# A change to a kernel

A Trainium2 kernel in Tile. Each change is traced through the code before it is run; then its result is given, and at the end why.

## The inputs

From the reference program:

~~~python
D_MODEL = 1024
BATCH = 1
SEQ = 512
DEPTH = 2
N_BRANCH = 4
BRANCH_W = D_MODEL // 2
N_GROUPS = 4
GROUP_W = BRANCH_W // N_GROUPS
POOL_WINDOWS = (2, 4, 8, 16)
CONV_K = 31
SHORT_K = 3
CHUNK = 128
N_PIECES = 12
N_BRANCH_COLS = N_PIECES * BRANCH_W
IN_COLS = N_BRANCH_COLS + N_BRANCH * D_MODEL
RMS_EPS = 1e-6
LN_EPS = 1e-5
kernel_name = "hybrid_gated_parallel_mixers"
_first_inputs = setup_inputs
_narrow_inputs = setup_inputs
_drawn_inputs = setup_inputs
def setup_inputs(seed: int = 0) -> dict:
    key = jax.random.key(seed)
    ks = jax.random.split(key, 20)
    f32 = jnp.float32
    nrm = lambda k, shape, scale: jax.random.normal(k, shape, f32) * scale
    return {
        "x": jax.random.normal(ks[0], (BATCH, SEQ, D_MODEL), f32),
        "norm_g": 1.0 + nrm(ks[1], (DEPTH, D_MODEL), 0.02),
        "w_in": nrm(ks[2], (DEPTH, D_MODEL, IN_COLS), D_MODEL ** -0.5),
        "pool_w": nrm(ks[3], (DEPTH, N_GROUPS, GROUP_W, GROUP_W), GROUP_W ** -0.5),
        "pool_scale": 1.0 + nrm(ks[4], (DEPTH, BRANCH_W), 0.02),
        "conv_w": nrm(ks[5], (DEPTH, CONV_K, BRANCH_W), CONV_K ** -0.5),
        "conv_b": nrm(ks[6], (DEPTH, BRANCH_W), 0.01),
        "conv_ln_g": 1.0 + nrm(ks[7], (DEPTH, BRANCH_W), 0.02),
        "conv_ln_b": nrm(ks[8], (DEPTH, BRANCH_W), 0.01),
        "sgu_ln_g": 1.0 + nrm(ks[9], (DEPTH, BRANCH_W), 0.02),
        "sgu_ln_b": nrm(ks[10], (DEPTH, BRANCH_W), 0.01),
        "sgu_w": nrm(ks[11], (DEPTH, N_GROUPS, CHUNK, CHUNK), CHUNK ** -0.5),
        "sgu_b": 1.0 + nrm(ks[12], (DEPTH, N_GROUPS, CHUNK), 0.01),
        "sc_w": nrm(ks[13], (DEPTH, SHORT_K, BRANCH_W), SHORT_K ** -0.5),
        "w_branch": nrm(ks[14], (DEPTH, N_BRANCH, BRANCH_W, D_MODEL), BRANCH_W ** -0.5),
        "w_o": nrm(ks[15], (DEPTH, D_MODEL, D_MODEL), D_MODEL ** -0.5),
        "final_g": 1.0 + nrm(ks[16], (D_MODEL,), 0.02),
    }
def setup_inputs(seed=0):
    import zlib
    import numpy as np
    out = dict(_first_inputs(seed))
    spreads = {}
    factors = {'pool_scale': 8.0,
     'conv_b': 8.0,
     'conv_ln_g': 8.0,
     'conv_ln_b': 8.0,
     'sgu_ln_g': 8.0,
     'sgu_ln_b': 8.0,
     'sgu_b': 8.0,
     'final_g': 2.865}
    for name, (base, spread) in spreads.items():
        noise = np.random.default_rng([zlib.crc32(name.encode()), seed]).standard_normal(out[name].shape)
        drawn = base * np.exp(spread * noise) if base else spread * noise
        out[name] = __import__('jax').numpy.asarray(drawn.astype(out[name].dtype))
    for name, factor in factors.items():
        out[name] = (out[name] * factor).astype(out[name].dtype)
    return out
def setup_inputs(seed=0):
    out = dict(_narrow_inputs(seed))
    wider = {'pool_scale': 4.27,
     'conv_ln_g': 5.14,
     'conv_ln_b': 10.63,
     'sgu_ln_g': 5.39,
     'sgu_ln_b': 10.87,
     'sgu_b': 7.45,
     'final_g': 3.22}
    for name, times in wider.items():
        mean = out[name].mean()
        out[name] = (mean + times * (out[name] - mean)).astype(out[name].dtype)
    return out
def setup_inputs(seed=0):
    import zlib
    import numpy as np
    out = dict(_drawn_inputs(seed))
    spreads = {}
    factors = {}
    for name, (base, spread) in spreads.items():
        noise = np.random.default_rng([zlib.crc32(name.encode()), seed]).standard_normal(out[name].shape)
        drawn = base * np.exp(spread * noise) if base else spread * noise
        out[name] = __import__('jax').numpy.asarray(drawn.astype(out[name].dtype))
    for name, factor in factors.items():
        out[name] = (out[name] * factor).astype(out[name].dtype)
    return out
~~~

## The kernel

This version passes the check below. Parts that the changes do not touch are left out, as marked.

~~~python
from contextlib import ExitStack
import concourse.bass as bass
import concourse.tile as tile
from concourse import mybir
from concourse.masks import make_identity
from concourse._compat import with_exitstack
F32 = mybir.dt.float32
F32R = mybir.dt.float32r
AF = mybir.ActivationFunctionType
ALU = mybir.AluOpType
P = 128
D = 1024
S = 512
DEPTH = 2
BW = 512
NB = 4
CONV_K = 31
SHORT_K = 3
WINDOWS = (2, 4, 8, 16)
NCOLS = 12 * BW
RMS_EPS = 1e-6
LN_EPS = 1e-5
KT = D // P
CT = BW // P
ST = S // P
R_CONV, R_CB, R_LG, R_LB, R_PS, R_SC, R_SB = 0, 31, 32, 33, 34, 35, 38
NR = 39
(P_X, P_GATE, C_A, C_B, C_GATE, G_U, G_V, G_GATE, S_B, S_C, S_X, S_GATE) = range(12)
RAW_BUFS = 9
W_BUFS = 5
LOOK = 4
LOOK_DMA = 5
WK = 19
RATE, RATE_FAST = 2.6, 0.7
START = ((2, 1), (4, 2), (4, 3))
@with_exitstack
def trunk(ctx, tc, x, norm_g, w_in, pool_w, pool_scale, conv_w, conv_b, conv_ln_g,
          conv_ln_b, sgu_ln_g, sgu_ln_b, sgu_w, sgu_b, sc_w, w_branch, w_o, final_g, out):
    nc = tc.nc
    mult, add, sub = ALU.mult, ALU.add, ALU.subtract
    const = ctx.enter_context(tc.tile_pool(name="const", bufs=1))
    rawp = ctx.enter_context(tc.tile_pool(name="rawp", bufs=RAW_BUFS))
    wp = ctx.enter_context(tc.tile_pool(name="wp", bufs=W_BUFS))
    hp = ctx.enter_context(tc.tile_pool(name="hp", bufs=1))
    zp = ctx.enter_context(tc.tile_pool(name="zp", bufs=1))
    accp = ctx.enter_context(tc.tile_pool(name="accp", bufs=2))
    wkp = ctx.enter_context(tc.tile_pool(name="wkp", bufs=WK))
    vecp = ctx.enter_context(tc.tile_pool(name="vecp", bufs=1))
    smp = ctx.enter_context(tc.tile_pool(name="smp", bufs=4))
    psp = ctx.enter_context(tc.tile_pool(name="psp", bufs=8, space=bass.MemoryType.PSUM))
    def psum():
        return psp.tile([P, 512], F32, name="ps", tag="ps")
    def wk(shape=(P, 512), dtype=F32, name="wk"):
        return wkp.tile(list(shape), dtype, name=name, tag="wk", padded_shape=[P, 544])
    def sg():
        return wk(name="sg")
    loads, items = [], []
    def load(src):
        loads.append(src)
        return len(loads) - 1
    def plain(src):
        i = load(src)
        items.append((i, i + 1, None, RATE))
    def fast(blocks):
# ... lines 65 to 68 left out
        d = [load(x) for x in b22]
        def by_dma(to, of):
            return lambda: nc.gpsimd.dma_start(out=raws[to], in_=raws[of], accum_op=add)
        def after_q5(h):
            def go():
                by_dma(e[h], d[h])()
                nc.vector.tensor_tensor(out=raws[a[h]], in0=raws[a[h]], in1=raws[d[h]], op=add)
            return go
# ... lines 77 to 84 left out
    QS = "1256374"
    for l in range(DEPTH):
        def rows256(src, c0, u):
            return src[u * 256:(u + 1) * 256, c0:c0 + 512]
        def win(c0, l=l):
            for u in range(KT // 2):
                plain(rows256(w_in[l], c0, u))
        def win_pair(c0, c1, l=l):
            fast([[rows256(w_in[l], c, 2 * j + h) for h in range(2)]
                  for j in range(2) for c in (c0, c1)])
        def merge_units(n, l=l):
            win_pair(NCOLS + n * D, NCOLS + n * D + 512)
            for c in range(2):
                for u in range(2):
                    plain(rows256(w_branch[l, n], c * 512, u))
        for p in (G_V, C_B, C_A):
            win(p * BW)
        win_pair(G_U * BW, G_GATE * BW)
        merge_units(2)
        for p in (P_GATE, P_X):
            win(p * BW)
        merge_units(0)
        for p in (S_X, S_C, S_B, S_GATE):
            win(p * BW)
        merge_units(3)
        win(C_GATE * BW)
        merge_units(1)
        for c in range(2):
            for u in range(KT // 2):
                plain(rows256(w_o[l], c * 512, u))
    raws, ready = {}, {}
    state = {"dma": 0, "prep": 0, "use": 0, "start": True, "credit": 0.0}
    background = []
    pending = []
    def later(n, fn):
        pending.append((state["use"] + n, fn))
    def pin(ins):
        if state["use"] == 0 and state["start"]:
            tc.keep_in_program_order(ins)
    def split(hi, lo, src):
        pin(nc.scalar.copy(out=hi, in_=src))
        pin(nc.vector.tensor_tensor(out=lo, in0=src, in1=hi.bitcast(F32), op=sub))
    def load_to(n):
        while state["dma"] < min(n, len(loads)):
            i = state["dma"]
            raw = rawp.tile([P, 2, 512], F32, name="raw", tag="raw")
            nc.sync.dma_start(out=raw, in_=loads[i].rearrange("(k p) c -> p k c", p=P))
            raws[i] = raw
            state["dma"] += 1
    def prep_to(n):
        while state["prep"] < min(n, len(items)):
# ... lines 136 to 138 left out
            hi = wp.tile([P, 2, 512], F32R, name="whi", tag="whi")
            lo = wp.tile([P, 2, 512], F32R, name="wlo", tag="wlo")
# ... lines 141 to 145 left out
    def unit():
# ... lines 147 to 158 left out
        return ready.pop(i)
    def mm3(ps, a, b, first, last, goes_on=False):
        (ah, al), (bh, bl) = a, b
        nc.tensor.matmul(ps, lhsT=ah, rhs=bh, start=first, stop=False, skip_group_check=goes_on)
        nc.tensor.matmul(ps, lhsT=ah, rhs=bl, start=False, stop=False, skip_group_check=goes_on)
        nc.tensor.matmul(ps, lhsT=al, rhs=bh, start=False, stop=last, skip_group_check=goes_on)
    def channel_major(act, n_units):
        ps = [psum() for _ in range(4)]
        for u in range(n_units):
            hi, lo = unit()
            for c in range(4):
                cs = slice(c * P, (c + 1) * P)
                for k in range(2):
                    kt = 2 * u + k
                    mm3(ps[c], (hi[:, k, cs], lo[:, k, cs]), act(kt),
                        kt == 0, kt == 2 * n_units - 1)
        return ps
    def seq_major(hT, s_outer):
        hH, hL = hT
        ps = [psum() for _ in range(ST)]
        us = [unit() for _ in range(KT // 2)] if s_outer else [None] * (KT // 2)
        def part(u, s):
            hi, lo = us[u]
            for k in range(2):
                kt = 2 * u + k
                mm3(ps[s], (hH[:, kt, s * P:(s + 1) * P], hL[:, kt, s * P:(s + 1) * P]),
                    (hi[:, k, :], lo[:, k, :]), kt == 0, kt == KT - 1)
        if s_outer:
            for s in range(ST):
                for u in range(KT // 2):
                    if u == 2 and s + 1 < ST:
                        s_outer[s]()
                    part(u, s)
        else:
            for u in range(KT // 2):
                us[u] = unit()
                for s in range(ST):
                    part(u, s)
        return ps
    def fast_product(hT, sT):
        (hH, hL), (sH, sL) = hT, sT
        def left(q, kt, s):
            if q in "124":
                j, i = {"1": (0, 0), "2": (1, 0), "4": (1, 1)}[q]
                cs = slice(i * 256 + s * P, i * 256 + (s + 1) * P)
                return hH[:, 4 * j + kt, cs], hL[:, 4 * j + kt, cs]
            n = "5673".index(q)
            cs = slice(s * P, (s + 1) * P)
            return sH[:, n, kt, cs], sL[:, n, kt, cs]
        def run(q, ps, first):
            for h in range(2):
                hi, lo = unit()
                for s in range(2):
                    for k in range(2):
                        mm3(ps[s], left(q, 2 * h + k, s), (hi[:, k, :], lo[:, k, :]),
                            first and h == 0 and k == 0, h == 1 and k == 1, not first)
        def kept_of(ps):
            t = [wk(name="part") for _ in range(2)]
            for s in range(2):
                nc.scalar.copy(out=t[s], in_=ps[s])
            return t
        x = [psum() for _ in range(2)]
        run("1", x, True)
        c11 = kept_of(x)
        y = [psum() for _ in range(2)]
        run("2", y, True)
        for s in range(2):
            nc.vector.tensor_tensor(out=c11[s], in0=y[s], in1=c11[s], op=add)
        yield "c11", c11
        v = [psum() for _ in range(2)]
        run("5", v, True)
        c22 = kept_of(v)
        run("6", x, False)
        c12 = kept_of(x)
        run("3", v, False)
        for s in range(2):
            nc.vector.tensor_tensor(out=c12[s], in0=v[s], in1=c12[s], op=sub)
        yield "c12", c12
        run("7", x, False)
        for s in range(2):
            nc.vector.tensor_tensor(out=c22[s], in0=c22[s], in1=x[s], op=sub)
        yield "c22", c22
        run("4", x, False)
        yield "c21", x
    ident = const.tile([P, P], F32, name="ident")
    make_identity(nc, ident)
    neghalf = const.tile([P, ST], F32, name="neghalf")
    nc.gpsimd.memset(neghalf, -0.5)
    inv_t = const.tile([P, 16], F32, name="inv_t")
    kept = const.tile([P, P], F32, name="kept")
    def late_constants():
        tc.keep_in_program_order(nc.gpsimd.memset(kept, 1.0))
        nc.gpsimd.affine_select(out=kept, in_=kept, compare_op=ALU.is_ge, fill=0.0, base=0,
                                pattern=[[-1, P]], channel_multiplier=1)
        for t in range(16):
            tc.keep_in_program_order(nc.gpsimd.memset(inv_t[:, t:t + 1], 1.0 / (t + 1)))
    inv_f = const.tile([P, P], F32, name="inv_f")
    nc.gpsimd.memset(inv_f, 1.0 / BW)
    inv_bw = const.tile([P, P], F32R, name="inv_bw")
    def rsqrt(o, v):
        nc.gpsimd.tensor_tensor(out=o, in0=v, in1=neghalf[:, :v.shape[1]], op=ALU.pow)
    def x_pair(i):
        tag = "zhi" if i == 0 else "zlo"
        return zp.tile([P, 2, D], F32, name="xs", tag=tag)
    def gain(src):
        g = vecp.tile([P, D], F32, name="gain", tag="gain")
        nc.sync.dma_start(out=g, in_=src[None, :].broadcast_to([P, D]))
        return [g[:, :512], g[:, 512:]]
    def inverse_rms(xs):
        junk = [wk(name="junk") for _ in range(2)]
        ss = smp.tile([P, 2], F32, name="ss", tag="ss")
        for h in range(2):
            pin(nc.scalar.activation(out=junk[h], in_=xs[:, h * 512:(h + 1) * 512],
                                     func=AF.Square, scale=1.0 / 32.0,
                                     accum_out=ss[:, h:h + 1]))
        ms = smp.tile([P, 1], F32, name="ms", tag="ms")
        pin(nc.vector.tensor_scalar(out=ms, in0=ss[:, 0:1], scalar1=ss[:, 1:2],
                                    scalar2=RMS_EPS, op0=add, op1=add))
        rstd = smp.tile([P, 1], F32, name="rstd", tag="rstd")
        rsqrt(rstd, ms)
        return rstd
    def scaled(xs, g):
        rstd = inverse_rms(xs)
        hs = [wk(name="hs") for _ in range(2)]
        for h in range(2):
            pin(nc.vector.scalar_tensor_tensor(out=hs[h], in0=xs[:, h * 512:(h + 1) * 512],
                                               scalar=rstd, in1=g[h], op0=mult, op1=mult))
        return hs
    def transposed(blocks, h, s, hT, kept=None):
        ps = psum()
        for k in range(4):
# ... lines 290 to 292 left out
        ps = ps.rearrange("p (k s) -> p k s", s=P)
        split(hT[0][:, 4 * h:4 * h + 4, cols], hT[1][:, 4 * h:4 * h + 4, cols], ps)
        if kept is not None:
            pin(nc.scalar.copy(out=kept[h][:, :, cols], in_=ps))
    def put_h(hs, s, hT):
        for h in range(2):
            transposed(hs[h], h, s, hT[:2], hT[2])
    def new_hT():
        return (hp.tile([P, KT, S], F32R, name="hhi", tag="hhi"),
                hp.tile([P, KT, S], F32R, name="hlo", tag="hlo"),
                [accp.tile([P, 4, S], F32, name="h32", tag="acc") for _ in range(2)])
    def left_sums(h32):
        sH = hp.tile([P, 4, 4, 256], F32R, name="shi", tag="shi")
        sL = hp.tile([P, 4, 4, 256], F32R, name="slo", tag="slo")
        a11, a21 = h32[0][:, :, :256], h32[0][:, :, 256:]
        a12, a22 = h32[1][:, :, :256], h32[1][:, :, 256:]
        def put(n, out, in0, in1, op):
            nc.vector.tensor_tensor(out=out, in0=in0, in1=in1, op=op)
            split(sH[:, n], sL[:, n], out)
        put(0, a22, a21, a22, sub)
        s1 = a22
        put(2, a21, a11, a21, sub)
        put(1, a11, s1, a11, sub)
        s2 = a11
        put(3, a12, a12, s2, add)
        return sH, sL
    x2d = x[0]
    out2d = out[0]
    x_mid = tc.dram_tile([S, D], F32, name="x_mid")
    xp = [x_pair(0), x_pair(1)]
    for h in range(2):
        cs = slice(h * 512, (h + 1) * 512)
        nc.sync.dma_start(out=xp[0][:, 0, cs], in_=x2d[:P, cs])
    g = gain(norm_g[0])
    for n, s in START:
# ... lines 328 to 330 left out
    hT = new_hT()
# ... lines 332 to 344 left out
        for r, n, src in ((R_CONV, CONV_K, conv_w[l]), (R_CB, 1, conv_b[l:l + 1]),
                          (R_LG, 1, conv_ln_g[l:l + 1]), (R_LB, 1, conv_ln_b[l:l + 1]),
                          (R_PS, 1, pool_scale[l:l + 1]), (R_SC, SHORT_K, sc_w[l]),
                          (R_SB, 1, sgu_b[l:l + 1].rearrange("o g t -> o (g t)"))):
            tc.keep_in_program_order(
                nc.gpsimd.dma_start(out=rows[b + r:b + r + n, :], in_=src))
    prm = const.tile([P, CT, DEPTH * NR], F32, name="prm")
    def load_params():
        nc.scalar.copy(out=inv_bw, in_=inv_f)
        for j in range(CT):
            ps = psum()
            nc.tensor.transpose(out=ps[:, :DEPTH * NR], in_=rows[:, j * P:(j + 1) * P],
                                identity=ident[:DEPTH * NR, :DEPTH * NR])
            nc.scalar.copy(out=prm[:, j, :], in_=ps[:, :DEPTH * NR])
    def load_layer(l):
        ln = vecp.tile([P, 2, BW], F32, name="ln", tag="gain")
        lng, lnb = ln[:, 0, :], ln[:, 1, :]
        nc.sync.dma_start(out=lng, in_=sgu_ln_g[l:l + 1, :].broadcast_to([P, BW]))
        nc.sync.dma_start(out=lnb, in_=sgu_ln_b[l:l + 1, :].broadcast_to([P, BW]))
        ws = wk(name="ws")
        nc.sync.dma_start(out=ws.rearrange("p (g s) -> p g s", s=P),
                          in_=sgu_w[l].rearrange("g t s -> t g s"))
        return lng, lnb, ws
    def load_pool(l):
        pw = wk(name="pw")
        nc.sync.dma_start(out=pw.rearrange("p (g d) -> p g d", d=P),
                          in_=pool_w[l].rearrange("g c d -> c g d"))
        return pw
    def pool_weights(pw):
        pwH, pwL = wk(dtype=F32R, name="pwH"), wk(dtype=F32R, name="pwL")
        split(pwH, pwL, pw)
        return pwH, pwL
    def mix_weights(ws):
        for gi in range(4):
            nc.vector.tensor_tensor(out=ws[:, gi * P:(gi + 1) * P],
                                    in0=ws[:, gi * P:(gi + 1) * P], in1=kept, op=mult)
        ps = psum()
        for gi in range(4):
            nc.tensor.transpose(out=ps[:, gi * P:(gi + 1) * P],
                                in_=ws[:, gi * P:(gi + 1) * P], identity=ident)
        wsH, wsL = wk(dtype=F32R, name="wsH"), wk(dtype=F32R, name="wsL")
        split(wsH, wsL, ps)
        return wsH, wsL
    def z_pair():
        return (zp.tile([P, 4, 512], F32R, name="zhi", tag="zhi"),
                zp.tile([P, 4, 512], F32R, name="zlo", tag="zlo"))
    def gated(ps):
        sig = sg()
        nc.scalar.activation(out=sig, in_=ps, func=AF.Sigmoid)
        t = wk(name="gate")
        nc.vector.tensor_tensor(out=t, in0=ps, in1=sig, op=mult)
        return t
    def layer_norm_rows(ps, dst):
        mv = smp.tile([P, ST, 2], F32, name="mv", tag="mv")
        for s in range(ST):
            st = smp.tile([P, 6], F32, name="st", tag="st")
            nc.vector.bn_stats(out=st, in_=ps[s])
            nc.vector.bn_aggr(out=mv[:, s, :], in_=st)
        ve = smp.tile([P, ST], F32, name="ve", tag="ve")
        nc.vector.tensor_scalar(out=ve, in0=mv[:, :, 1], scalar1=LN_EPS, scalar2=None, op0=add)
        rs = smp.tile([P, ST], F32, name="rs", tag="rs")
        rsqrt(rs, ve)
        for s in range(ST):
            nc.vector.tensor_scalar(out=dst[s], in0=ps[s], scalar1=mv[:, s, 0:1],
                                    scalar2=rs[:, s:s + 1], op0=sub, op1=mult)
    def first_half(xs, ps, square):
        ss = smp.tile([P, 3], F32, name="ss3", tag="ss3")
        nc.vector.tensor_tensor(out=xs[:, :512], in0=xs[:, :512], in1=ps, op=add)
        junk = wk(name="junk")
        nc.scalar.activation(out=junk, in_=xs[:, :512], func=AF.Square, scale=1.0 / 32.0,
                             accum_out=ss[:, 0:1])
        part = smp.tile([P, 1], F32, name="part", tag="part")
        nc.vector.tensor_scalar(out=part, in0=ss[:, 0:1], scalar1=RMS_EPS, scalar2=None, op0=add)
        return ss, part
    def second_half(xs, ps, firsts):
        own = tc.keep_in_program_order
        ss, part = firsts
# ... lines 422 to 427 left out
        ms = smp.tile([P, 1], F32, name="ms", tag="ms")
        own(nc.vector.tensor_scalar(out=ms, in0=ss[:, 1:2], scalar1=ss[:, 2:3], scalar2=part,
                                    op0=add, op1=add))
        rstd = smp.tile([P, 1], F32, name="rstd", tag="rstd")
        rsqrt(rstd, ms)
        return rstd
    def final_store(xs, xg, rstd, g, s):
        own = tc.keep_in_program_order
        o = [wk(name="o") for _ in range(2)]
        own(nc.scalar.activation(out=o[0], in_=xg, func=AF.Copy, scale=rstd))
        own(nc.vector.scalar_tensor_tensor(out=o[1], in0=xs[:, 512:], scalar=rstd, in1=g[1],
                                           op0=mult, op1=mult))
        for c in range(2):
            nc.sync.dma_start(out=out2d[s * P:(s + 1) * P, c * 512:(c + 1) * 512], in_=o[c])
    for l in range(DEPTH):
        hH, hL, h32 = hT
        acth = lambda kt, hH=hH, hL=hL: (hH[:, kt, :], hL[:, kt, :])
        def par(j, r, l=l):
            return prm[:, j, l * NR + r:l * NR + r + 1]
        lng, lnb, ws = load_layer(l)
        psv = seq_major(hT[:2], [lambda s=s: put_h(hss[s + 1], s + 1, hT) for s in range(ST - 1)])
        if l == 0:
            later(2, load_params)
        wsH, wsL = mix_weights(ws)
        vn = [wk(name="vn") for _ in range(ST)]
        layer_norm_rows(psv, vn)
        vH, vL = z_pair()
        for s in range(ST):
            nc.vector.tensor_tensor(out=vn[s], in0=vn[s], in1=lng, op=mult)
            nc.gpsimd.tensor_tensor(out=vn[s], in0=vn[s], in1=lnb, op=add)
            split(vH[:, s, :], vL[:, s, :], vn[s])
        sT = left_sums(h32)
        ps = channel_major(acth, KT // 2)
        sgb = [wk(name="sgb") for _ in range(CT)]
        for j in range(CT):
            nc.scalar.activation(out=sgb[j], in_=ps[j], func=AF.Sigmoid)
        ps = channel_major(acth, KT // 2)
        y_in, y = [], []
        for j in range(CT):
            t = wk((P, S + CONV_K - 1), name="y_in")
            nc.gpsimd.memset(t[:, :CONV_K - 1], 0.0)
            nc.vector.tensor_tensor(out=t[:, CONV_K - 1:], in0=ps[j], in1=sgb[j], op=mult)
            y_in.append(t)
        y = [wk(name="y") for _ in range(CT)]
        def tap(j, k, y=y, y_in=y_in, par=par):
            src = y_in[j][:, k:k + S]
            if k == 0:
                nc.vector.tensor_scalar(out=y[j], in0=src, scalar1=par(j, R_CONV),
                                        scalar2=par(j, R_CB), op0=mult, op1=add)
            else:
                nc.vector.scalar_tensor_tensor(out=y[j], in0=src, scalar=par(j, R_CONV + k),
                                               in1=y[j], op0=mult, op1=add)
        for j in range(CT):
            for k in range(CONV_K):
                background.append(lambda j=j, k=k: tap(j, k))
        sp = [wk(name="sp") for _ in range(ST)]
        u_sb = [None] * ST
        got = {}
        for name, c in fast_product(hT[:2], sT):
            got[name] = c
            if name not in ("c12", "c22"):
                continue
            for j in range(2):
                sig = sg()
                nc.scalar.activation(out=sig, in_=c[j], func=AF.Sigmoid)
                nc.vector.tensor_tensor(out=c[j], in0=c[j], in1=sig, op=mult)
        for j in range(2):
            for i, (u, g_) in enumerate((("c11", "c12"), ("c21", "c22"))):
                nc.vector.tensor_tensor(out=got[g_][j], in0=got[u][j], in1=got[g_][j], op=mult)
                u_sb[2 * i + j] = got[g_][j]
        z_sgu = []
        def sgu_mix(par=par, sp=sp, u_sb=u_sb, wsH=wsH, wsL=wsL, vH=vH, vL=vL):
            for gi in range(4):
                ps = psum()
                mm3(ps, (wsH[:, gi * P:(gi + 1) * P], wsL[:, gi * P:(gi + 1) * P]),
                    (vH[:, :, gi * P:(gi + 1) * P], vL[:, :, gi * P:(gi + 1) * P]), True, True)
                for s in range(ST):
                    nc.vector.scalar_tensor_tensor(
                        out=sp[s][:, gi * P:(gi + 1) * P], in0=ps[:, s * P:(s + 1) * P],
                        scalar=par(gi, R_SB), in1=u_sb[s][:, gi * P:(gi + 1) * P], op0=add, op1=mult)
        def sgu_out(sp=sp, z_sgu=z_sgu):
            z_sgu.extend(z_pair())
            for j in range(CT):
                ps = psum()
                for s in range(ST):
                    nc.tensor.transpose(out=ps[:, s * P:(s + 1) * P],
                                        in_=sp[s][:, j * P:(j + 1) * P], identity=ident)
                split(z_sgu[0][:, j, :], z_sgu[1][:, j, :], ps)
        later(3, sgu_mix)
        later(7, sgu_out)
        z_conv, cgate, wide_rs = [], [], []
        def conv_sum(y=y):
            t = [wk(name="ysum") for _ in range(2)]
            for i in range(2):
                nc.gpsimd.tensor_tensor(out=t[i], in0=y[2 * i], in1=y[2 * i + 1], op=add)
            nc.gpsimd.tensor_tensor(out=t[0], in0=t[0], in1=t[1], op=add)
            hi, lo = wk(dtype=F32R, name="chi"), wk(dtype=F32R, name="clo")
            split(hi, lo, t[0])
            later(3, lambda: conv_center((hi, lo)))
        def conv_center(halves, y=y):
# ... lines 528 to 534 left out
            for i, k in ((0, 1), (2, 3), (0, 2)):
                nc.gpsimd.tensor_tensor(out=sq[i], in0=sq[i], in1=sq[k], op=add)
            later(5, lambda: conv_var(sq[0]))
        def conv_var(sq, wide_rs=wide_rs):
            ps = psum()
            for b in range(ST):
                nc.tensor.matmul(ps[:, b:b + 1], lhsT=sq[:, b * P:(b + 1) * P],
                                 rhs=inv_f[:, 0:1], start=True, stop=True)
            ve = smp.tile([P, ST], F32, name="ve", tag="ve")
            nc.vector.tensor_scalar(out=ve, in0=ps[:, :ST], scalar1=LN_EPS, scalar2=None, op0=add)
            rs = smp.tile([P, ST], F32, name="rs", tag="rs")
            rsqrt(rs, ve)
            wide = wk(name="wide").rearrange("p (b s) -> p b s", s=P)
            nc.vector.tensor_copy(out=wide, in_=rs[:, :, None].broadcast_to([P, ST, P]))
            wide_rs.append(wide)
        def conv_out(y=y, cgate=cgate, par=par, z_conv=z_conv, wide_rs=wide_rs):
            wide = wide_rs[0]
            rs = psum()
# ... lines 553 to 556 left out
            for j in range(CT):
                nc.vector.tensor_tensor(out=y[j], in0=y[j], in1=rs, op=mult)
                sig = sg()
                nc.scalar.activation(out=sig, in_=y[j], func=AF.Sigmoid, scale=par(j, R_LG),
                                     bias=par(j, R_LB))
                nc.scalar.activation(out=y[j], in_=y[j], func=AF.Identity, scale=par(j, R_LG),
                                     bias=par(j, R_LB))
                nc.vector.tensor_tensor(out=y[j], in0=y[j], in1=sig, op=mult)
                nc.vector.tensor_tensor(out=y[j], in0=y[j], in1=cgate[j], op=mult)
                split(z_conv[0][:, j, :], z_conv[1][:, j, :], y[j])
        acc = []
        def merge(z, first, last, acc=acc, hT=hT, sT=sT):
            gates = [[None, None] for _ in range(ST)]
            for name, c in fast_product(hT[:2], sT):
                half, col = int(name[1]) - 1, int(name[2]) - 1
                for j in range(2):
                    to = c[j] if name != "c21" else sg()
                    nc.scalar.activation(out=to, in_=c[j], func=AF.Sigmoid)
                    gates[2 * half + j][col] = to
            if first:
                acc.extend(accp.tile([P, ST, 512], F32, name="acc", tag="acc") for _ in range(2))
            zH, zL = z
            for c in range(2):
                psb = [psum() for _ in range(ST)]
                for u in range(2):
                    hi, lo = unit()
                    for s in range(ST):
                        ss = slice(s * P, (s + 1) * P)
                        for k in range(2):
                            kt = 2 * u + k
                            mm3(psb[s], (zH[:, kt, ss], zL[:, kt, ss]),
                                (hi[:, k, :], lo[:, k, :]), kt == 0, kt == CT - 1)
                        if last and (c, u) == (1, 1):
                            transposed(acc[0][:, s, :], 0, s, mT)
                for s in range(ST):
                    a, g_ = acc[c][:, s, :], gates[s][c]
                    if first:
                        nc.vector.tensor_tensor(out=a, in0=psb[s], in1=g_, op=mult)
                    else:
                        nc.vector.tensor_tensor(out=g_, in0=psb[s], in1=g_, op=mult)
                        nc.vector.tensor_tensor(out=a, in0=a, in1=g_, op=add)
        merge(z_sgu, True, False)
        pw = load_pool(l)
        ps = channel_major(acth, KT // 2)
        pgate = [gated(ps[j]) for j in range(CT)]
        ps = channel_major(acth, KT // 2)
        z_pool = z_pair()
        for j, win_n in enumerate(WINDOWS):
            xt = wk((P, 16 + S), name="px")
            nc.gpsimd.memset(xt[:, :16], 0.0)
            nc.scalar.copy(out=xt[:, 16:], in_=ps[j])
            cur, w = xt, 1
            while w < win_n:
                lo = 16 - (win_n - 2 * w)
                nxt = wk((P, 16 + S), name="pw")
                nc.vector.tensor_tensor(out=nxt[:, lo:], in0=cur[:, lo:],
                                        in1=cur[:, lo - w:16 + S - w], op=add)
                cur, w = nxt, 2 * w
            pooled = wk(name="pooled")
            nc.vector.scalar_tensor_tensor(out=pooled, in0=cur[:, 16:], scalar=1.0 / win_n,
                                           in1=xt[:, 16:], op0=mult, op1=sub)
            e = win_n - 1
            head = smp.tile([P, 16], F32, name="head", tag="head")
            nc.vector.tensor_tensor(out=head[:, :e], in0=cur[:, 16:16 + e], in1=inv_t[:, :e],
                                    op=mult)
            nc.vector.tensor_tensor(out=pooled[:, :e], in0=head[:, :e], in1=xt[:, 16:16 + e],
                                    op=sub)
            if j == 0:
                pwH, pwL = pool_weights(pw)
            ph = wk(dtype=F32R, name="ph")
            pl = wk(dtype=F32R, name="pl")
            split(ph, pl, pooled)
            def mix(j=j, ph=ph, pl=pl, par=par, pgate=pgate, z_pool=z_pool, pwH=pwH, pwL=pwL):
                pm = psum()
                mm3(pm, (pwH[:, j * P:(j + 1) * P], pwL[:, j * P:(j + 1) * P]), (ph, pl),
                    True, True)
                zf = pgate[j]
                nc.vector.scalar_tensor_tensor(out=zf, in0=pm, scalar=par(j, R_PS), in1=zf,
                                               op0=mult, op1=mult)
                split(z_pool[0][:, j, :], z_pool[1][:, j, :], zf)
            later(6 + 2 * j, mix)
        merge(z_pool, False, False)
        ps = channel_major(acth, KT // 2)
        sx = []
        for j in range(CT):
            t = wk(name="sx")
            nc.scalar.copy(out=t, in_=ps[j])
            sx.append(t)
        ps = channel_major(acth, KT // 2)
        sacc = []
        for j in range(CT):
            t = wk((P, S + SHORT_K - 1), name="cx")
            nc.gpsimd.memset(t[:, :SHORT_K - 1], 0.0)
            nc.vector.tensor_tensor(out=t[:, SHORT_K - 1:], in0=ps[j], in1=sx[j], op=mult)
            a = wk(name="sacc")
            nc.vector.tensor_scalar(out=a, in0=t[:, :S], scalar1=par(j, R_SC), scalar2=None,
                                    op0=mult)
            for k in range(1, SHORT_K):
                nc.vector.scalar_tensor_tensor(out=a, in0=t[:, k:k + S], scalar=par(j, R_SC + k),
                                               in1=a, op0=mult, op1=add)
            sacc.append(a)
        ps = channel_major(acth, KT // 2)
        for j in range(CT):
            nc.vector.tensor_tensor(out=sacc[j], in0=sacc[j], in1=ps[j], op=mult)
        ps = channel_major(acth, KT // 2)
        z_sc = z_pair()
        for j in range(CT):
            t = gated(ps[j])
            nc.vector.tensor_tensor(out=t, in0=t, in1=sacc[j], op=mult)
            split(z_sc[0][:, j, :], z_sc[1][:, j, :], t)
        while background:
            background.pop(0)()
        later(2, conv_sum)
        merge(z_sc, False, False)
        ps = channel_major(acth, KT // 2)
        cgate.extend(gated(ps[j]) for j in range(CT))
        later(2, conv_out)
        mT = (hp.tile([P, KT, S], F32R, name="mhi", tag="shi"),
              hp.tile([P, KT, S], F32R, name="mlo", tag="slo"))
        merge(z_conv, False, True)
        xp = [x_pair(0), x_pair(1)]
        x_src = x2d if l == 0 else x_mid
# ... lines 679 to 682 left out
        def o_part(u, c, s, w):
            for k in range(2):
                kt = 2 * u + k
                ss = slice(s * P, (s + 1) * P)
                mm3(pso[s][c], (mT[0][:, kt, ss], mT[1][:, kt, ss]),
                    (w[0][:, k, :], w[1][:, k, :]), kt == 0, kt == KT - 1)
# ... lines 689 to 726 left out
_INS = ["x", "norm_g", "w_in", "pool_w", "pool_scale", "conv_w", "conv_b", "conv_ln_g",
        "conv_ln_b", "sgu_ln_g", "sgu_ln_b", "sgu_w", "sgu_b", "sc_w", "w_branch", "w_o",
        "final_g"]
def kernel(**inputs):
# ... lines 731 to 736 left out
    for name in _INS:
        a = np.ascontiguousarray(inputs[name])
        arrays[f"in_{name}"] = a
        args.append(nc.dram_tensor(f"in_{name}", a.shape, mybir.dt.from_np(a.dtype),
                                   kind="ExternalInput").ap())
    args.append(nc.dram_tensor("out_0", (1, S, D), F32, kind="ExternalOutput").ap())
# ... lines 743 to 747 left out
~~~

## The check

Each version is built for the chip and then run in the instruction-level simulator with its race detector on. The run must end, and the outputs must be finite and agree with the reference within bounds. A version can fail by a data race, a semaphore race, a deadlock, NaN or inf, wrong values, a read of memory that it has not written, or a refusal by the build. The simulator fills memory that was never written with NaN and refuses most reads of bytes that still belong to an earlier tile. Tile gives a tile its slot at its first write; tiles of one tag take their slots in the order in which the code first writes them, while other ready work may be reordered; a deadlock over slots is found when the kernel is built.

## Change 1, to the kernel above

~~~diff
--- before.py
+++ after.py
@@ -30,7 +30,7 @@
 W_BUFS = 5
 LOOK = 4
 LOOK_DMA = 5
-WK = 19
+WK = 16
 RATE, RATE_FAST = 2.6, 0.7
 START = ((2, 1), (4, 2), (4, 3))
 @with_exitstack
@@ -45,13 +45,14 @@
     zp = ctx.enter_context(tc.tile_pool(name="zp", bufs=1))
     accp = ctx.enter_context(tc.tile_pool(name="accp", bufs=2))
     wkp = ctx.enter_context(tc.tile_pool(name="wkp", bufs=WK))
+    yp = ctx.enter_context(tc.tile_pool(name="yp", bufs=1))
     vecp = ctx.enter_context(tc.tile_pool(name="vecp", bufs=1))
-    smp = ctx.enter_context(tc.tile_pool(name="smp", bufs=4))
+    smp = ctx.enter_context(tc.tile_pool(name="smp", bufs=3))
     psp = ctx.enter_context(tc.tile_pool(name="psp", bufs=8, space=bass.MemoryType.PSUM))
     def psum():
         return psp.tile([P, 512], F32, name="ps", tag="ps")
     def wk(shape=(P, 512), dtype=F32, name="wk"):
-        return wkp.tile(list(shape), dtype, name=name, tag="wk", padded_shape=[P, 544])
+        return wkp.tile(list(shape), dtype, name=name, tag="wk", padded_shape=[P, 528])
     def sg():
         return wk(name="sg")
     loads, items = [], []
@@ -97,15 +98,15 @@
             for c in range(2):
                 for u in range(2):
                     plain(rows256(w_branch[l, n], c * 512, u))
-        for p in (G_V, C_B, C_A):
-            win(p * BW)
+        win(G_V * BW)
+        win_pair(C_A * BW, C_B * BW)
         win_pair(G_U * BW, G_GATE * BW)
         merge_units(2)
-        for p in (P_GATE, P_X):
+        for p in (P_X, P_GATE):
             win(p * BW)
         merge_units(0)
-        for p in (S_X, S_C, S_B, S_GATE):
-            win(p * BW)
+        win_pair(S_C * BW, S_X * BW)
+        win_pair(S_B * BW, S_GATE * BW)
         merge_units(3)
         win(C_GATE * BW)
         merge_units(1)
@@ -259,7 +260,8 @@
         nc.gpsimd.tensor_tensor(out=o, in0=v, in1=neghalf[:, :v.shape[1]], op=ALU.pow)
     def x_pair(i):
         tag = "zhi" if i == 0 else "zlo"
-        return zp.tile([P, 2, D], F32, name="xs", tag=tag)
+        return zp.tile([P, 2, D], F32, name="xs", tag=tag,
+                       padded_shape=[P, 2, D + 4 if i == 0 else D])
     def gain(src):
         g = vecp.tile([P, D], F32, name="gain", tag="gain")
         nc.sync.dma_start(out=g, in_=src[None, :].broadcast_to([P, D]))
@@ -307,15 +309,39 @@
         a11, a21 = h32[0][:, :, :256], h32[0][:, :, 256:]
         a12, a22 = h32[1][:, :, :256], h32[1][:, :, 256:]
         def put(n, out, in0, in1, op):
-            nc.vector.tensor_tensor(out=out, in0=in0, in1=in1, op=op)
-            split(sH[:, n], sL[:, n], out)
-        put(0, a22, a21, a22, sub)
-        s1 = a22
-        put(2, a21, a11, a21, sub)
-        put(1, a11, s1, a11, sub)
-        s2 = a11
-        put(3, a12, a12, s2, add)
-        return sH, sL
+            def go():
+                nc.vector.tensor_tensor(out=out, in0=in0, in1=in1, op=op)
+                split(sH[:, n], sL[:, n], out)
+            return go
+        return (sH, sL), [put(0, a22, a21, a22, sub), put(1, a22, a22, a11, sub),
+                          put(3, a12, a12, a22, add), put(2, a21, a11, a21, sub)]
+    def turned(t, to):
+        ps = psum()
+        for j in range(CT):
+            nc.tensor.transpose(out=ps[:, j * P:(j + 1) * P], in_=t[:, j * P:(j + 1) * P],
+                                identity=ident)
+        to(ps.rearrange("p (j s) -> p j s", s=P))
+    def pair_to_channels(hT, sT, front, to):
+        got = {}
+        done = {}
+        for name, c in fast_product(hT, sT):
+            got[name] = c
+            if name in ("c12", "c22"):
+                for j in range(2):
+                    front(c[j])
+            if name == "c12":
+                for j in range(2):
+                    nc.vector.tensor_tensor(out=c[j], in0=got["c11"][j], in1=c[j], op=mult)
+            if name == "c22":
+                for j in range(2):
+                    turned(got["c12"][j], lambda b, j=j: to(j, b))
+        for j in range(2):
+            nc.vector.tensor_tensor(out=got["c22"][j], in0=got["c21"][j], in1=got["c22"][j],
+                                    op=mult)
+        def rest():
+            for j in range(2):
+                turned(got["c22"][j], lambda b, j=j: to(2 + j, b))
+        return rest
     x2d = x[0]
     out2d = out[0]
     x_mid = tc.dram_tile([S, D], F32, name="x_mid")
@@ -386,7 +412,7 @@
         split(wsH, wsL, ps)
         return wsH, wsL
     def z_pair():
-        return (zp.tile([P, 4, 512], F32R, name="zhi", tag="zhi"),
+        return (zp.tile([P, 4, 512], F32R, name="zhi", tag="zhi", padded_shape=[P, 4, 514]),
                 zp.tile([P, 4, 512], F32R, name="zlo", tag="zlo"))
     def gated(ps):
         sig = sg()
@@ -448,39 +474,48 @@
         psv = seq_major(hT[:2], [lambda s=s: put_h(hss[s + 1], s + 1, hT) for s in range(ST - 1)])
         if l == 0:
             later(2, load_params)
-        wsH, wsL = mix_weights(ws)
         vn = [wk(name="vn") for _ in range(ST)]
-        layer_norm_rows(psv, vn)
-        vH, vL = z_pair()
         for s in range(ST):
-            nc.vector.tensor_tensor(out=vn[s], in0=vn[s], in1=lng, op=mult)
-            nc.gpsimd.tensor_tensor(out=vn[s], in0=vn[s], in1=lnb, op=add)
-            split(vH[:, s, :], vL[:, s, :], vn[s])
-        sT = left_sums(h32)
-        ps = channel_major(acth, KT // 2)
-        sgb = [wk(name="sgb") for _ in range(CT)]
-        for j in range(CT):
-            nc.scalar.activation(out=sgb[j], in_=ps[j], func=AF.Sigmoid)
-        ps = channel_major(acth, KT // 2)
-        y_in, y = [], []
-        for j in range(CT):
-            t = wk((P, S + CONV_K - 1), name="y_in")
-            nc.gpsimd.memset(t[:, :CONV_K - 1], 0.0)
-            nc.vector.tensor_tensor(out=t[:, CONV_K - 1:], in0=ps[j], in1=sgb[j], op=mult)
-            y_in.append(t)
+            nc.scalar.copy(out=vn[s], in_=psv[s])
+        mixing = []
+        def norm_v(vn=vn, lng=lng, lnb=lnb, mixing=mixing):
+            layer_norm_rows(vn, vn)
+            vH, vL = z_pair()
+            for s in range(ST):
+                nc.vector.tensor_tensor(out=vn[s], in0=vn[s], in1=lng, op=mult)
+                nc.gpsimd.tensor_tensor(out=vn[s], in0=vn[s], in1=lnb, op=add)
+                split(vH[:, s, :], vL[:, s, :], vn[s])
+            mixing.extend((vH, vL))
+        def mixing_weights(ws=ws, mixing=mixing):
+            mixing.extend(mix_weights(ws))
+        sT, sums = left_sums(h32)
+        for i, go in enumerate(sums):
+            later(2 * i, go)
+        later(12, mixing_weights)
+        later(13, norm_v)
+        y_in = yp.tile([P, CT, S + CONV_K - 1], F32, name="y_in", tag="y_in")
+        nc.gpsimd.memset(y_in[:, :, :CONV_K - 1], 0.0)
+        def sigmoid_of(t):
+            nc.scalar.activation(out=t, in_=t, func=AF.Sigmoid)
+        def into_y(s, bank, y_in=y_in):
+            cs = slice(CONV_K - 1 + s * P, CONV_K - 1 + (s + 1) * P)
+            nc.scalar.copy(out=y_in[:, :, cs], in_=bank)
+        rest = pair_to_channels(hT[:2], sT, sigmoid_of, into_y)
         y = [wk(name="y") for _ in range(CT)]
         def tap(j, k, y=y, y_in=y_in, par=par):
-            src = y_in[j][:, k:k + S]
+            src = y_in[:, j, k:k + S]
             if k == 0:
                 nc.vector.tensor_scalar(out=y[j], in0=src, scalar1=par(j, R_CONV),
                                         scalar2=par(j, R_CB), op0=mult, op1=add)
             else:
                 nc.vector.scalar_tensor_tensor(out=y[j], in0=src, scalar=par(j, R_CONV + k),
                                                in1=y[j], op0=mult, op1=add)
-        for j in range(CT):
-            for k in range(CONV_K):
-                background.append(lambda j=j, k=k: tap(j, k))
-        sp = [wk(name="sp") for _ in range(ST)]
+        def conv_begins(rest=rest, tap=tap):
+            rest()
+            for j in range(CT):
+                for k in range(CONV_K):
+                    background.append(lambda j=j, k=k: tap(j, k))
+        later(2, conv_begins)
         u_sb = [None] * ST
         got = {}
         for name, c in fast_product(hT[:2], sT):
@@ -496,22 +531,24 @@
                 nc.vector.tensor_tensor(out=got[g_][j], in0=got[u][j], in1=got[g_][j], op=mult)
                 u_sb[2 * i + j] = got[g_][j]
         z_sgu = []
-        def sgu_mix(par=par, sp=sp, u_sb=u_sb, wsH=wsH, wsL=wsL, vH=vH, vL=vL):
+        def sgu_mix(par=par, u_sb=u_sb, mixing=mixing):
+            wsH, wsL, vH, vL = mixing
             for gi in range(4):
                 ps = psum()
                 mm3(ps, (wsH[:, gi * P:(gi + 1) * P], wsL[:, gi * P:(gi + 1) * P]),
                     (vH[:, :, gi * P:(gi + 1) * P], vL[:, :, gi * P:(gi + 1) * P]), True, True)
                 for s in range(ST):
+                    cs = slice(gi * P, (gi + 1) * P)
                     nc.vector.scalar_tensor_tensor(
-                        out=sp[s][:, gi * P:(gi + 1) * P], in0=ps[:, s * P:(s + 1) * P],
-                        scalar=par(gi, R_SB), in1=u_sb[s][:, gi * P:(gi + 1) * P], op0=add, op1=mult)
-        def sgu_out(sp=sp, z_sgu=z_sgu):
+                        out=u_sb[s][:, cs], in0=ps[:, s * P:(s + 1) * P],
+                        scalar=par(gi, R_SB), in1=u_sb[s][:, cs], op0=add, op1=mult)
+        def sgu_out(u_sb=u_sb, z_sgu=z_sgu):
             z_sgu.extend(z_pair())
             for j in range(CT):
                 ps = psum()
                 for s in range(ST):
                     nc.tensor.transpose(out=ps[:, s * P:(s + 1) * P],
-                                        in_=sp[s][:, j * P:(j + 1) * P], identity=ident)
+                                        in_=u_sb[s][:, j * P:(j + 1) * P], identity=ident)
                 split(z_sgu[0][:, j, :], z_sgu[1][:, j, :], ps)
         later(3, sgu_mix)
         later(7, sgu_out)
@@ -565,7 +602,7 @@
                 nc.vector.tensor_tensor(out=y[j], in0=y[j], in1=cgate[j], op=mult)
                 split(z_conv[0][:, j, :], z_conv[1][:, j, :], y[j])
         acc = []
-        def merge(z, first, last, acc=acc, hT=hT, sT=sT):
+        def merge(z, first, last, mid=None, acc=acc, hT=hT, sT=sT):
             gates = [[None, None] for _ in range(ST)]
             for name, c in fast_product(hT[:2], sT):
                 half, col = int(name[1]) - 1, int(name[2]) - 1
@@ -575,6 +612,8 @@
                     gates[2 * half + j][col] = to
             if first:
                 acc.extend(accp.tile([P, ST, 512], F32, name="acc", tag="acc") for _ in range(2))
+            if mid is not None:
+                mid()
             zH, zL = z
             for c in range(2):
                 psb = [psum() for _ in range(ST)]
@@ -598,9 +637,8 @@
         merge(z_sgu, True, False)
         pw = load_pool(l)
         ps = channel_major(acth, KT // 2)
-        pgate = [gated(ps[j]) for j in range(CT)]
-        ps = channel_major(acth, KT // 2)
         z_pool = z_pair()
+        pgate, mixes = [], []
         for j, win_n in enumerate(WINDOWS):
             xt = wk((P, 16 + S), name="px")
             nc.gpsimd.memset(xt[:, :16], 0.0)
@@ -623,51 +661,61 @@
                                     op=sub)
             if j == 0:
                 pwH, pwL = pool_weights(pw)
-            ph = wk(dtype=F32R, name="ph")
-            pl = wk(dtype=F32R, name="pl")
-            split(ph, pl, pooled)
-            def mix(j=j, ph=ph, pl=pl, par=par, pgate=pgate, z_pool=z_pool, pwH=pwH, pwL=pwL):
+            split(z_pool[0][:, j, :], z_pool[1][:, j, :], pooled)
+            def mix(j=j, par=par, pgate=pgate, z_pool=z_pool, pwH=pwH, pwL=pwL):
                 pm = psum()
-                mm3(pm, (pwH[:, j * P:(j + 1) * P], pwL[:, j * P:(j + 1) * P]), (ph, pl),
-                    True, True)
+                mm3(pm, (pwH[:, j * P:(j + 1) * P], pwL[:, j * P:(j + 1) * P]),
+                    (z_pool[0][:, j, :], z_pool[1][:, j, :]), True, True)
                 zf = pgate[j]
                 nc.vector.scalar_tensor_tensor(out=zf, in0=pm, scalar=par(j, R_PS), in1=zf,
                                                op0=mult, op1=mult)
                 split(z_pool[0][:, j, :], z_pool[1][:, j, :], zf)
-            later(6 + 2 * j, mix)
+            mixes.append(mix)
+        ps = channel_major(acth, KT // 2)
+        pgate.extend(gated(ps[j]) for j in range(CT))
+        for j in range(CT):
+            later(2 + 2 * j, mixes[j])
         merge(z_pool, False, False)
-        ps = channel_major(acth, KT // 2)
-        sx = []
-        for j in range(CT):
-            t = wk(name="sx")
-            nc.scalar.copy(out=t, in_=ps[j])
-            sx.append(t)
-        ps = channel_major(acth, KT // 2)
-        sacc = []
-        for j in range(CT):
-            t = wk((P, S + SHORT_K - 1), name="cx")
-            nc.gpsimd.memset(t[:, :SHORT_K - 1], 0.0)
-            nc.vector.tensor_tensor(out=t[:, SHORT_K - 1:], in0=ps[j], in1=sx[j], op=mult)
-            a = wk(name="sacc")
-            nc.vector.tensor_scalar(out=a, in0=t[:, :S], scalar1=par(j, R_SC), scalar2=None,
-                                    op0=mult)
-            for k in range(1, SHORT_K):
-                nc.vector.scalar_tensor_tensor(out=a, in0=t[:, k:k + S], scalar=par(j, R_SC + k),
-                                               in1=a, op0=mult, op1=add)
-            sacc.append(a)
-        ps = channel_major(acth, KT // 2)
-        for j in range(CT):
-            nc.vector.tensor_tensor(out=sacc[j], in0=sacc[j], in1=ps[j], op=mult)
-        ps = channel_major(acth, KT // 2)
-        z_sc = z_pair()
-        for j in range(CT):
-            t = gated(ps[j])
-            nc.vector.tensor_tensor(out=t, in0=t, in1=sacc[j], op=mult)
-            split(z_sc[0][:, j, :], z_sc[1][:, j, :], t)
-        while background:
-            background.pop(0)()
-        later(2, conv_sum)
-        merge(z_sc, False, False)
+        cx = zp.tile([P, CT, S + SHORT_K - 1], F32, name="cx", tag="zhi")
+        nc.gpsimd.memset(cx[:, :, :SHORT_K - 1], 0.0)
+        def into_cx(s, bank, cx=cx):
+            cs = slice(SHORT_K - 1 + s * P, SHORT_K - 1 + (s + 1) * P)
+            nc.scalar.copy(out=cx[:, :, cs], in_=bank)
+        rest = pair_to_channels(hT[:2], sT, lambda t: None, into_cx)
+        sacc = zp.tile([P, CT, S], F32, name="sacc", tag="zlo")
+        def short_conv(rest=rest, cx=cx, sacc=sacc, par=par):
+            rest()
+            for j in range(CT):
+                nc.vector.tensor_scalar(out=sacc[:, j, :], in0=cx[:, j, :S],
+                                        scalar1=par(j, R_SC), scalar2=None, op0=mult)
+                for k in range(1, SHORT_K):
+                    nc.vector.scalar_tensor_tensor(out=sacc[:, j, :], in0=cx[:, j, k:k + S],
+                                                   scalar=par(j, R_SC + k), in1=sacc[:, j, :],
+                                                   op0=mult, op1=add)
+        later(2, short_conv)
+        def silu_of(t):
+            sig = sg()
+            nc.scalar.activation(out=sig, in_=t, func=AF.Sigmoid)
+            nc.vector.tensor_tensor(out=t, in0=t, in1=sig, op=mult)
+        outs = []
+        def out_of(s, bank, sacc=sacc, outs=outs):
+            t = wk(name="zf").rearrange("p (j s) -> p j s", s=P)
+            nc.vector.tensor_tensor(out=t, in0=bank, in1=sacc[:, :, s * P:(s + 1) * P], op=mult)
+            outs.append(t)
+        rest = pair_to_channels(hT[:2], sT, silu_of, out_of)
+        z_sc = []
+        def short_out(rest=rest, outs=outs, z_sc=z_sc):
+            rest()
+            z_sc.extend(z_pair())
+            for s in range(ST):
+                cs = slice(s * P, (s + 1) * P)
+                split(z_sc[0][:, :, cs], z_sc[1][:, :, cs], outs[s])
+        later(2, short_out)
+        def conv_ends():
+            while background:
+                background.pop(0)()
+            later(1, conv_sum)
+        merge(z_sc, False, False, conv_ends)
         ps = channel_major(acth, KT // 2)
         cgate.extend(gated(ps[j]) for j in range(CT))
         later(2, conv_out)
~~~

### Trace

1. Hunks in order.
 - `WK` 19→16; `padded_shape` 544→528; new pool `yp` (1 buffer); `smp` 4→3.
 - Weight order: `win_pair(C_A, C_B)`, P_X before P_GATE, `win_pair(S_C, S_X)`, `win_pair(S_B, S_GATE)`.
 - `x_pair` and `z_pair` padding on tag `zhi`.
 - `left_sums` returns closures in the order 0, 1, 3, 2; new `turned` and `pair_to_channels`.
 - Layer start: `vn` copied from PSUM; `norm_v`, `mixing_weights`, sums deferred; `y_in` one tile; `conv_begins`.
 - `sgu_mix`/`sgu_out` work in `u_sb`; `sp` removed.
 - `merge` gains `mid`.
 - Pool branch: split goes into `z_pool`, mixes at 2+2j.
 - Short conv: `cx` on `zhi`, `sacc` on `zlo`, `short_conv`, `short_out`, `conv_ends`.

2. Space, in bytes per partition. Old `wkp`: 19·544·4 = 41344. New: 16·528·4 = 33792. `yp`: 4·542·4 = 8672. `zhi` grows 8192→8224. `smp` has nine printed 32-byte tags and `head` at 64, 352 per buffer, so 1408→1056. Net: -7552+8672+32-352 = +800.
 Total: const 3392, raw 36864, w 40960, hp 65536, zp 16416, acc 16384, wk 33792, yp 8672, vec 4096, smp 1056 = 227168. The 224 KiB partition is 229376, leaving 2208, from which the DMA-descriptor scratch still comes off. The old total was 226368, already above 208 KiB, and it built, so the build does not stop this kernel at 208 KiB. It fits on the printed tiles; a tile in an unprinted line could change that.

3. Unit order against consumption. G_V 4 units, C pair 14, G pair 14, branch 2 14+4, P_X 4, P_GATE 4, branch 0 18, S_C/S_X 14, S_B/S_GATE 14, branch 3 18, C_GATE 4, branch 1 18, w_o 8. The code calls `seq_major`, `pair_to_channels`, `fast_product`, `merge`, two `channel_major`, `merge`, two pairs, `merge`, `channel_major`, `merge`: the same sequence. Pool reads `ps` of P_X first, then gates P_GATE, as the list gives.

4. Are the left sums still the same? Old: slot 0 = a21-a22 = s1; slot 2 = a11-a21; slot 1 = s1-a11 = s2; slot 3 = a12+s2. New `put(1, a22, a22, a11, sub)` gives s1-a11; `put(3, a12, a12, a22, add)` adds s2; `put(2, a21, a11, a21, sub)` still has an untouched a11. Equal values. Timing in layer 0: use is 4, so the sums are due at 4, 6, 8, 10. Runs go 1, 2, 5, 6, 3, 7, 4, at units 4, 6, 8, 10, 12, 14, 16, needing slots 0, 1, 3, 2 at 8, 10, 12, 14. Each is emitted before its reader, even if `load_params` (due 6) heads the queue and holds put 0 until 6.

5. Deferred producers. `mixing_weights` is due at 16, `norm_v` at 17, inside the 14 units that end at 18. `mixing` thus holds wsH, wsL, vH, vL before `sgu_mix` at 32+3 = 35 unpacks it in that order. `conv_begins` is due at 20. The copies free `psv` at once, and `layer_norm_rows(vn, vn)` reads written SBUF.

6. Values of a pair. In the C pair c11/c21 are C_A and c12/c22 are C_B; sigmoid lands on C_B, products follow. `turned` puts channel block j of a row block s at column j·128, and `into_y` copies [P, 4, 128] to columns 30+128s. s = 0, 1 come at c22, s = 2, 3 in `rest`. S_C·S_X needs no front; S_B·silu(S_GATE)·sacc equals the old product. `outs` is appended 0, 1, 2, 3 and split by the same s. Transposes read SBUF and write PSUM, fp32 to fp32; GpSimd memsets only SBUF. Legal.

7. Single-buffer tags. `zhi`: x, vH, z_sgu, z_pool, cx, z_sc, z_conv. cx is memset after `merge(z_pool)` has read z_pool. z_sc is split in `short_out`, after `short_conv` read cx. `zlo`: sacc is read last by `out_of(3)` in `rest()`, which precedes `z_sc.extend`. Sizes agree: 4·514 = 2·1028. The mix reads z_pool[:, j] in `mm3` and overwrites it in the closing `split`, a tracked write after read on the same tile. No cycle here.

8. Does `wk` exceed 16 live slots?
 - C pair: vn 4, ws 1, c11/c22/c12 6: 11.
 - G pair: ws 2, y 4, parts 6, sig 1 or 2: 13 to 14.
 - Merge of sgu: y 4, u_sb 4, c11 2, c22 2: 12; sgu_out at +7 precedes c12; gates 8 + y 4 = 12.
 - Pool merge: about 12.
 - Sc merge, early: y 4, zf 4, c22 2, c11 2: 12.
 - Sc merge with `conv_sum` at U+1: gates 8, y 4, t 2 = 14; then t[0], chi, clo make 15. Sixteen suffice.
 - `conv_center` falls at U+4, after the gates are used.

9. Order at the end of conv. conv_sum U+1, conv_center U+4, conv_var U+9, `conv_out` at U+8+2 = U+10. So `wide_rs[0]` is appended one unit before it is read. `conv_ends` drains all taps first.

10. PSUM: a product keeps x and v, 4 banks; `turned`, `mix_weights` and conv add one or two at a time. `merge` holds 4, and `C_GATE` 4 plus what conv_center uses. Eight hold. TensorE queue order and tracked dependencies cover the bank reads; the Trainium skill warns that same-bank access by two engines is an error, and every reader here follows its writer through the tile's dependencies.

11. `smp` at 3. Could four tiles of one tag be live at once? `layer_norm_rows` uses `st` one at a time; mv, ve, rs one each. `head` is short-lived. But `first_half` returns ss3 and part, held until `second_half`. If all four s run `first_half` before the first `second_half`, the fourth ss3 waits for the first, while wk tiles must be first written in code order: a cycle. The calls sit in lines 689 to 726, left out. The printed `W_BUFS = 5` would allow the last c = 0 unit and four c = 1 units to be held, so an order by s is possible. It stays open.

12. Forecast. Values, order, slots and lifetimes close on the printed lines. The riskiest new access is the wk peak of 15 at `conv_sum`, closed by `WK = 16`. What stays open is ss3/part with three buffers, which would be a build-time deadlock. No printed line shows four live, so a pass is forecast, with deadlock the main alternative.

Verdict before the run: it passes the check (chance of passing: 66 in 100).

### Result

The version deadlocked.

~~~text
DeadlockException: Deadlock detected!
Tile ln_4626 (needed by I-4627, InstDMACopy from kernel.py::388) is waiting for a slot of tag 'gain' of pool 'vecp' (bufs=1); all of that tag's slots are held by gain_4248.
Tile ss3_4420 (needed by I-4423, InstActivation from kernel.py::440) is waiting for a slot of tag 'ss3' (without tag= or offset=, a tile's tag is its name) of pool 'smp' (bufs=3); all of that tag's slots are held by ss3_4402, ss3_4408, ss3_4414.
Tile whi_4654 (needed by I-4656, InstTensorCopy from kernel.py::126) is waiting for a slot of tag 'whi' (without tag= or offset=, a tile's tag is its name) of pool 'wp' (bufs=5); all of that tag's slots are held by whi_4462, whi_4492, whi_4498, whi_4643, whi_4647.
Tile raw_4652 (needed by I-4653, InstDMACopy from kernel.py::132) is waiting for a slot of tag 'raw' (without tag= or offset=, a tile's tag is its name) of pool 'rawp' (bufs=9); all of that tag's slots are held by raw_4372, raw_4430, raw_4460, raw_4490, raw_4496, raw_4635, raw_4637, raw_4639, raw_4641.
If the tiles on a line above must be live at the same time, raise bufs= for their tag or give some of them another tag.
  line 791, in kernel: with tile.TileContext(nc) as tc:
~~~

## Trying a fix

Step 11 left this fault open: ss3_4420 is the fourth statistics tile of `first_half`, while ss3_4402, ss3_4408 and ss3_4414 hold all three buffers. The `smp` change 4→3 caused it; four `smp` buffers could exceed step 2's space, so only the held tags get four.

~~~diff
--- before.py
+++ after.py
@@ -49,4 +49,5 @@
     vecp = ctx.enter_context(tc.tile_pool(name="vecp", bufs=1))
     smp = ctx.enter_context(tc.tile_pool(name="smp", bufs=3))
+    heldp = ctx.enter_context(tc.tile_pool(name="heldp", bufs=4))
     psp = ctx.enter_context(tc.tile_pool(name="psp", bufs=8, space=bass.MemoryType.PSUM))
     def psum():
@@ -277,5 +278,5 @@
         pin(nc.vector.tensor_scalar(out=ms, in0=ss[:, 0:1], scalar1=ss[:, 1:2],
                                     scalar2=RMS_EPS, op0=add, op1=add))
-        rstd = smp.tile([P, 1], F32, name="rstd", tag="rstd")
+        rstd = heldp.tile([P, 1], F32, name="rstd", tag="rstd")
         rsqrt(rstd, ms)
         return rstd
@@ -435,10 +436,10 @@
                                     scalar2=rs[:, s:s + 1], op0=sub, op1=mult)
     def first_half(xs, ps, square):
-        ss = smp.tile([P, 3], F32, name="ss3", tag="ss3")
+        ss = heldp.tile([P, 4], F32, name="ss3", tag="ss3")
         nc.vector.tensor_tensor(out=xs[:, :512], in0=xs[:, :512], in1=ps, op=add)
         junk = wk(name="junk")
         nc.scalar.activation(out=junk, in_=xs[:, :512], func=AF.Square, scale=1.0 / 32.0,
                              accum_out=ss[:, 0:1])
-        part = smp.tile([P, 1], F32, name="part", tag="part")
+        part = ss[:, 3:4]
         nc.vector.tensor_scalar(out=part, in0=ss[:, 0:1], scalar1=RMS_EPS, scalar2=None, op0=add)
         return ss, part
@@ -455,5 +456,5 @@
         own(nc.vector.tensor_scalar(out=ms, in0=ss[:, 1:2], scalar1=ss[:, 2:3], scalar2=part,
                                     op0=add, op1=add))
-        rstd = smp.tile([P, 1], F32, name="rstd", tag="rstd")
+        rstd = heldp.tile([P, 1], F32, name="rstd", tag="rstd")
         rsqrt(rstd, ms)
         return rstd
~~~

Four row blocks get four `ss3` tiles; `part` becomes column 3 of the same tile, and `rstd` regains four buffers. The small pools take 3·256 + 4·64 = 1024 bytes against 1056, so space shrinks by 32. Left-out lines could use column 3 or hide another slot cycle, and numerical or race faults after the build remain untested, yet a pass is likelier than not. Chance of passing: 80 in 100.

The patched version passed the check.

The pass confirms that four `ss3` slots, with `part` as column 3 of the same tile, free the stalled order, which bears out the cause; the patched version was not run on a chip. The patch cures the fault and gives up only the cut to three buffers for `ss3`, for `part`, which now lies in the `ss3` tile, and for `rstd`. That `rstd` needed four is not proven: the message does not name it, and no run tested that hunk alone.

## Why change 1 failed

The rule, from the message: tiles of one tag that are live at the same time need as many `bufs` as there are of them, or some of them need another tag. An `ss3` slot stays taken from `first_half` to `second_half`, which unpacks `ss, part = firsts` and still reads `ss[:, 1:2]` and `ss[:, 2:3]`. Before the change the same halves were protected by `bufs=4` in `smp`, one slot for each of the `ST` = 4 row blocks.

On a chip. The build stops while the instructions are being ordered, so no program exists and nothing reaches a chip.

The trace in hindsight. Step 11 went wrong at its weighing. It described the wait that the message reports, "the fourth ss3 waits for the first", then left it open. The message does not name the order of the `wk` tiles, which the step gave as the other side of the cycle, and the calls of the two halves are in left-out lines. The step left the question open, and step 12 let "No printed line shows four live" turn an open question into a forecast of a pass. The printed code pointed the other way: `first_half` hands `ss` and `part` over to `second_half`, a split that suggests other work between the halves; `ST` is 4; and `smp` had exactly 4 buffers before. With a cut from four to three in that pool, deadlock was the better forecast, though the printed lines alone do not prove it.

Step 8 was incomplete: it stopped its count before the w_o part. Its U is counted from `mid()`, after the 14 units of the gates' product, so U+4 is the end of the merge's four branch units. Whether `conv_center` then runs just before or just after the gates of column 1 are read depends on `unit`, whose lines are left out, so "after the gates are used" was stated more firmly than the printed code allows. The patched version passed with `WK = 16`, so the slots sufficed, though the run does not confirm the count of 15. Step 2's sum of 227168 is right on its own figures, and the patched version needs 32 bytes less.

To carry over. When a change lowers the `bufs` of a pool, count for each tag how many tiles can still have a use ahead when the next one is first written. Tiles that one function returns and a later one reads are easy to miss. A helper split into two halves per row block suggests one tile per row block.
